# A change to a kernel

A Trainium2 kernel in raw Bass. Each change is traced through the code before it is run; then its result is given, and at the end why.

## The inputs

From the reference program:

~~~python
D_MODEL = 1024
BATCH = 1
SEQ = 1024
DEPTH = 1
D_MIX = D_MODEL
RET_HEADS = 8
RET_HEAD_DIM = 64
RET_WIDTH = RET_HEADS * RET_HEAD_DIM
RET_CHUNK = 128
ROPE_BASE = 10000.0
DSA_HEADS = 8
DSA_HEAD_DIM = 64
DSA_WIDTH = DSA_HEADS * DSA_HEAD_DIM
DSA_LATENT = 128
IDX_HEADS = 8
IDX_DIM = 64
IDX_TOPK_MAX = 256
Q_BLOCK = 128
PLE_DIM = 256
D_FF = -(-8 * D_MODEL // (3 * 256)) * 256
EPS = 1e-6
IN_COLS = 4 * RET_WIDTH + DSA_WIDTH + DSA_LATENT + IDX_HEADS * IDX_DIM + IDX_DIM + IDX_HEADS
kernel_name = "hymba_style_retention_dsa_hybrid"
_drawn_inputs = setup_inputs
def setup_inputs(seed: int = 0) -> dict:
    key = jax.random.key(seed)
    ks = jax.random.split(key, 24)
    f32 = jnp.float32
    def nrm(k, shape, fan_in):
        return jax.random.normal(k, shape, f32) * (fan_in ** -0.5)
    def gain(k, shape):
        return 1.0 + 0.02 * jax.random.normal(k, shape, f32)
    def bias(k, shape):
        return 0.02 * jax.random.normal(k, shape, f32)
    L = DEPTH
    x = jax.random.normal(ks[0], (BATCH, SEQ, D_MODEL), f32)
    p = jax.random.normal(ks[1], (DEPTH, BATCH, SEQ, PLE_DIM), f32)
    offsets = jax.random.randint(ks[2], (BATCH, 1), 0, 1024, dtype=jnp.int32)
    positions = offsets + jnp.arange(SEQ, dtype=jnp.int32)[None, :]
    return {
        "x": x,
        "p": p,
        "positions": positions,
        "pre_mix_g": gain(ks[3], (L, D_MODEL)),
        "w_in": nrm(ks[4], (L, D_MODEL, IN_COLS), D_MODEL),
        "ret_norm_g": gain(ks[5], (L, RET_HEADS, RET_HEAD_DIM)),
        "ret_norm_b": bias(ks[6], (L, RET_HEADS, RET_HEAD_DIM)),
        "kv_norm_g": gain(ks[7], (L, DSA_LATENT)),
        "idx_k_norm_g": gain(ks[8], (L, IDX_DIM)),
        "idx_k_norm_b": bias(ks[9], (L, IDX_DIM)),
        "w_uk": nrm(ks[10], (L, DSA_HEADS, DSA_HEAD_DIM, DSA_LATENT), DSA_HEAD_DIM),
        "w_uv": nrm(ks[11], (L, DSA_HEADS, DSA_LATENT, DSA_HEAD_DIM), DSA_LATENT),
        "w_out": nrm(ks[12], (L, D_MIX, D_MODEL), D_MIX),
        "post_mix_g": gain(ks[13], (L, D_MODEL)),
        "pre_ffn_g": gain(ks[14], (L, D_MODEL)),
        "w_ffn_gate": nrm(ks[15], (L, D_MODEL, D_FF), D_MODEL),
        "w_ffn_up": nrm(ks[16], (L, D_MODEL, D_FF), D_MODEL),
        "w_ffn_down": nrm(ks[17], (L, D_FF, D_MODEL), D_FF),
        "post_ffn_g": gain(ks[18], (L, D_MODEL)),
        "w_ple_up": nrm(ks[19], (L, PLE_DIM, D_MODEL), PLE_DIM),
        "w_ple_gate": nrm(ks[20], (L, D_MODEL, D_MODEL), D_MODEL),
        "ple_norm_g": gain(ks[21], (L, D_MODEL)),
    }
def setup_inputs(seed=0):
    import zlib
    import numpy as np
    out = dict(_drawn_inputs(seed))
    spreads = {}
    factors = {'ret_norm_g': 20.082,
     'ret_norm_b': 19.814,
     'kv_norm_g': 5.943,
     'idx_k_norm_g': 3.347,
     'idx_k_norm_b': 3.91,
     'post_mix_g': 3.679,
     'pre_ffn_g': 3.819,
     'post_ffn_g': 19.524,
     'ple_norm_g': 23.85}
    for name, (base, spread) in spreads.items():
        noise = np.random.default_rng([zlib.crc32(name.encode()), seed]).standard_normal(out[name].shape)
        drawn = base * np.exp(spread * noise) if base else spread * noise
        out[name] = __import__('jax').numpy.asarray(drawn.astype(out[name].dtype))
    for name, factor in factors.items():
        out[name] = (out[name] * factor).astype(out[name].dtype)
    return out
~~~

## The kernel

This version passes the check below. Parts that the changes do not touch are left out, as marked.

~~~python
from contextlib import ExitStack
import numpy as np
import concourse.bass as bass
from concourse import mybir
F32 = mybir.dt.float32
F32R = mybir.dt.float32r
I32 = mybir.dt.int32
ALU = mybir.AluOpType
ACT = mybir.ActivationFunctionType
AX = mybir.AxisListType
P = 128
S = 1024
D = 1024
RT = S // P
KT = D // P
H = 8
HD = 64
NP = H // 2
# ... lines 19 to 42 left out
    return np.tile(inv_freq, (P, 1)), np.eye(P, dtype=np.float32), scales
# ... lines 44 to 48 left out
def build(nc, x, p, positions, pre_mix_g, w_in, ret_norm_g, ret_norm_b, kv_norm_g, idx_k_norm_g,
# ... lines 50 to 55 left out
    def sb(name, shape, at, dt=F32):
        return nc.alloc_sbuf_tensor_at(name, shape, dt, offset=base + int(at * kb))
# ... lines 58 to 75 left out
    at = 0
# ... lines 77 to 82 left out
    XTH = sb("xth", [P, KT, S], 12, F32R)
    XTL = sb("xtl", [P, KT, S], 44, F32R)
# ... lines 85 to 89 left out
    QW = S - B0 * P
    QS = sb("qs", [P, H, QW], 148, F32R)
    AQ = sb("aq", [P, NP, S], 148)
    CKVT = sb("ckvt", [P, S], 164)
    CKV = sb("ckv", [P, RT, P], 8)
    sc_off = [sum(range(B0 + 1, b + 1)) * P for b in range(B0, RT)]
    SC = [sb(f"sc{b}", [P, (b + 1) * P], 176 + sc_off[b - B0] * 4 / kb) for b in range(B0, RT)]
    GIN = sb("gin", [P, D], 176)
    ANG = sb("ang", [P, RT, 32], 180)
    ANK = sb("ank", [P, RT, 32], 181)
    ANR = sb("anr", [P, RT, 32], 182)
    NTMP = sb("ntmp", [P, RT, P], 176)
    NXM = sb("nxm", [P, RT, HD], 184)
    KN = sb("kn", [P, RT, P], 186)
    KH = sb("kh", [P, S], 192.5, F32R)
    KL = sb("kl", [P, S], 196.5, F32R)
    AC = sb("ac", [P, RT, SMALL], 200.5)
    STG = [sb(f"stg{i}", [P, RW], 200.5 + 2.5 * i) for i in range(2)]
    RT1 = sb("rt1", [P, 256], 205.5)
    RP = [sb(f"rp{i}", [P, RT, RW], 108 + 20 * i) for i in range(2)]
    QKT = [sb("qkt0", [P, RT, 256], 60), sb("qkt1", [P, RT, 256], 24)]
    ST = [sb(f"st{i}", [P, 256], 36 + i) for i in range(3)]
    RST = [sb("rst0", [P, RT, P], 72), sb("rst1", [P, RT, P], 54)]
    O = [sb(f"o{i}", [P, RT, P], a) for i, a in enumerate((42, 46, 164))]
    SGR = [sb("sgr0", [P, RT, P], 50), sb("sgr1", [P, RT, P], 172)]
    PT1 = sb("pt1", [P, RT, P], 20)
    Y = sb("y", [P, RT, P], 12)
    RG = sb("rg", [P, 512], 16)
    RB = sb("rb", [P, 512], 18)
    YRT = [sb(f"yrt{i}", [P, S], a) for i, a in enumerate((168, 192.5, 196.5, 200.5))]
    WO = sb("wo", [P, NP, D], 92)
    WOR = sb("wor", [P, NP, D], 76)
    WOL = sb("wol", [P, NP, D], 76, F32R)
    WOH = sb("woh", [P, NP, D], 92, F32R)
    YRL = [sb(f"yrl{i}", [P, S], a, F32R) for i, a in enumerate((168, 192.5, 196.5, 200.5))]
    YRH = [sb(f"yrh{i}", [P, S], a, F32R) for i, a in enumerate((32, 68, 116, 120))]
    WUK = sb("wuk", [P, H, 2, HD], 112)
    KEYS_HI = [sb(f"keys_hi{h}", [P, S], a, F32R) for h, a in enumerate((172, 80, 76, 84, 88, 108, 140, 200.5))]
    KEYS_LO = [sb(f"keys_lo{m}", [P, S], a, F32R) for m, a in enumerate((168, 192.5, 196.5, 64))]
    WUV = sb("wuv", [P, H, P], 68)
    FTR = sb("ftr", [P, KT, S], 12)
    XR = [sb(f"xr{i}", [P, D], 44 + 4 * i) for i in range(2)]
# ... lines 132 to 137 stand in the diff
    YD = sb("yd", [P, 512], 132)
    YDT = sb("ydt", [P, NP, P], 134)
    MXS = sb("mxs", [P, D], 136)
    FN = sb("fn", [P, D], 2)
    JB = sb("jb", [P, D], 205.5, mybir.dt.bfloat16)
    MXA = sb("mxa", [P, D], 144)
    M0S = [sb(f"m0s{i}", [P, D], a) for i, a in enumerate((136, 144))]
    FTH = [sb(f"fth{i}", [P, KT, 512], a, F32R) for i, a in enumerate((148, 44))]
    FTL = sb("ftl", [P, KT, S], 12, F32R)
    WR0 = [sb(f"wrf{j}", [P, KT, P], a) for j, a in enumerate((72, 80))]
    RAWS = [sb(f"raws{i}", [P, 2, KT, P], a) for i, a in enumerate((60, 164))]
    WH = [sb(f"wh{i}", [P, 2, KT, P], 172 + 16 * i, F32R) for i in range(2)]
    WL = [sb(f"wl{i}", [P, 2, KT, P], 180 + 16 * i, F32R) for i in range(2)]
    SG = [sb("sg0", [P, 512], 204), sb("sg1", [P, 512], 10)]
    GH = [sb(f"gh{i}", [P, KT, P], a, F32R) for i, a in enumerate((68, 108))]
    GL = [sb(f"gl{i}", [P, KT, P], a, F32R) for i, a in enumerate((60, 164))]
    UH = [sb(f"uh{i}", [P, 4, P], a, F32R) for i, a in enumerate((72, 136))]
    UL = [sb(f"ul{i}", [P, 4, P], a, F32R) for i, a in enumerate((66, 170))]
    SS = [sb(f"ss{i}", [P, 4, 4, P], a) for i, a in enumerate((2, 188))]
    SSL = [sb(f"ssl{i}", [P, 4, 4, P], a, F32R) for i, a in enumerate((2, 188))]
    SSH = [sb(f"ssh{i}", [P, 4, 4, P], a, F32R) for i, a in enumerate((172, 196))]
    T_AT = {1: (76, 100), 2: (92, 120), 3: (84, 112), 4: (128, 140)}
    TS = {i: sb(f"ts{i}", [P, 4, 512], a[0]) for i, a in T_AT.items()}
    TL = {i: sb(f"tl{i}", [P, 4, 512], a[0], F32R) for i, a in T_AT.items()}
    TH = {i: sb(f"th{i}", [P, 4, 512], a[1], F32R) for i, a in T_AT.items()}
    S1B = sb("s1b", [P, 512], 44)
    U2B = sb("u2b", [P, 512], 48)
    U3B = sb("u3b", [P, 512], 138)
    HBP = [sb(f"hbp{i}", [P, 2, 512], a) for i, a in enumerate((136, 108))]
    HBX = sb("hbx", [P, 4, S], 12)
    HB = [[HBX[:, 2 * j:2 * j + 2, 512:S] for j in range(2)],
          [sb(f"hb{j}", [P, 2, 512], 180 + 4 * j)[:, :, :] for j in range(2)]]
    WT = {b: sb(f"wt{b}", [P, 512], a) for b, a in ((11, 10), (12, 46), (21, 50), (22, 74))}
    RING = ((60, 62, 64, 66), (172, 174, 176, 178), (2, 4, 6, 8), (68, 70, 72, 168), (188, 190, 192, 194),
            (196, 198, 200, 202))
    RWA = [sb(f"ra{i}", [P, 512], a[0]) for i, a in enumerate(RING)]
    RWB = [sb(f"rb{i}", [P, 512], a[1]) for i, a in enumerate(RING)]
    AL = [sb(f"al{i}", [P, 512], a[0], F32R) for i, a in enumerate(RING)]
    BL = [sb(f"bl{i}", [P, 512], a[1], F32R) for i, a in enumerate(RING)]
    AH = [sb(f"ah{i}", [P, 512], a[2], F32R) for i, a in enumerate(RING)]
    BH = [sb(f"bh{i}", [P, 512], a[3], F32R) for i, a in enumerate(RING)]
    FO = sb("fo", [P, 2, RT, 512], 12)
    FO0 = sb("fo0", [P, RT, 512], 28)
    FO1 = sb("fo1", [P, RT, 512], 12)
    WG = sb("wg", [P, KT, 2, D], 76, F32R)
    WGR = sb("wgr", [P, KT, 2, D], 76)
    WUR = sb("wur", [P, 2, D], 156)
    WUH = sb("wuh", [P, 2, D], 148, F32R)
    WUL = sb("wul", [P, 2, D], 156, F32R)
    PTR = sb("ptr", [P, 2, S], 180)
    PTH = sb("pth", [P, 2, S], 44, F32R)
    PTL = sb("ptl", [P, 2, S], 52, F32R)
    XS = [[sb(f"xs{i}{j}", [P, 512], a) for j, a in enumerate(b)] for i, b in enumerate(((164, 166), (10, 74)))]
    X2H = [sb(f"x2h{i}", [P, KT, P], a, F32R) for i, a in enumerate((180, 196))]
    X2L = [sb(f"x2l{i}", [P, KT, P], a, F32R) for i, a in enumerate((184, 200))]
    GPF2 = sb("gpf2", [P, D], 140)
    GPL = sb("gpl", [P, D], 144)
    UG = [sb("ug0", [P, D], 60), sb("ug1", [P, D], 64)]
    UU = [sb("uu0", [P, D], 172), sb("uu1", [P, D], 176)]
    SGG = sb("sgg", [P, D], 2)
    JK2 = sb("jk2", [P, 512], 204)
# ... lines 199 to 204 stand in the diff
        v_link p_link v_nrm p_nrs t_nt a_nt t_ix a_rl v_acc p_caus v_mask p_tri p_rot
        t_rb a_rb t_sc a_st p_st t_ro a_o a_silu p_zero v_lnv p_lnr v_y t_yr a_yrt
        t_lg v_lm a_ex t_tp a_tp t_pv a_ots t_ms a_ms v_ms a_mss p_mr x1_made a_fss p_fr fn_made
        a_fth v_ftl v_ts v_tl v_ws v_hs v_wt move_wt a_gh v_gl t_gu a_sg v_ht a_dhh v_dhl t_dn a_fo v_fo
        a_wgh v_wgl a_pth v_ptl a_sqs v_wv p_wr v_x2 t_x2 a_x2h v_x2l t_gt t_em a_sig v_u v_uv p_ur
        v_out load_tab load_pos load_const load_gin load_gain load_wuk load_wo
        load_retg load_pn t_kb a_qhi p_gm st_x1 t_m0 a_m0 mix_sum load_mx p_yl v_yl v_wol a_yrh""".split()
    s = {n: sem(n) for n in names}
    load_x = [sem(f"load_x{i}") for i in range(RT)]
    load_raw = [sem(f"load_raw{i}") for i in range(4)]
    load_w0 = [sem(f"load_w0{i}") for i in range(2)]
    st_ret = [sem(f"st_ret{i}") for i in range(2)]
    st_m0 = [sem(f"st_m0{i}") for i in range(2)]
    st_out = [sem(f"st_out{i}") for i in range(2)]
    load_rp = [[sem(f"load_rp{i}{h}") for h in "ab"] for i in range(2)]
    load_xr = [sem(f"load_xr{i}") for i in range(2)]
    load_wr = [sem(f"load_wr{i}") for i in range(2)]
    load_dr = [sem(f"load_dr{i}") for i in range(6)]
    st_h = [sem(f"st_h{i}") for i in range(2)]
    load_wg = [sem(f"load_wg{i}") for i in range(2)]
    load_xs = [sem(f"load_xs{i}") for i in range(2)]
    NCH = 7
    block = ctx.enter_context(nc.Block())
    def pair(j, n=1024):
        return PS[:, 1024 * j:1024 * j + n]
    def raw_slot(n):
        return n if n < KT else n % 4
    def raw_count(n):
        return 16 * ((n - KT) // 4 + 1)
    def width(c):
        return SMALL if c == 0 else 512
    def unit_width(g):
        return 512 - B0 * P if KT <= g < KT + 4 else width(g // KT)
    IX0, ITEMS, PER = 2 * KT, (RT - B0) * H, 3
    def items(g):
        return range(max(0, (g - IX0) * PER), min(ITEMS, (g - IX0 + 1) * PER)) if g >= IX0 else range(0)
    EARLY, BETWEEN, AHEAD_ROUNDS, MIX_ROUNDS = 28, (2, 0, 0, 2), 7, 14
# ... lines 242 to 250 left out
    HALF = (slice(0, HD), slice(HD, P))
    def query_cols(g):
        return slice(0, 512 - B0 * P) if g < KT + 4 else slice(512 - B0 * P, S - B0 * P)
# ... lines 254 to 358 left out
    def _(sp):
# ... lines 360 to 398 left out
        row_gain(KVG, kv_norm_g, "load_const")
        row_gain(IKG, idx_k_norm_g, "load_const")
        row_gain(IKB, idx_k_norm_b, "load_const")
        for g in range(-4, LAST):
            if g + 12 < LAST:
                proj_weights(g + 12)
            if 0 <= g - 17 < NP * RT:
                store_retention(g - 17)
        sp.wait_ge(s["t_unit"], 6 * RT)
        for hp in range(NP):
            for i in range(2):
                sp.wait_ge(st_ret[i], 16 * 4 * (hp + 1))
            if hp == 1:
                sp.wait_ge(s["t_unit"], LAST)
                for dst, g in ((RG, ret_norm_g), (RB, ret_norm_b)):
                    sp.dma_start(dst[:, :], g[0:1].rearrange("a h d -> a (h d)").to_broadcast([P, 512]))\
                      .then_inc(s["load_retg"], 16)
            for half in range(2):
                rows = slice(half * RT // 2, (half + 1) * RT // 2)
                if hp >= 2:
                    sp.wait_ge(s["a_silu"], hp - 1)
                    sp.wait_ge(s["t_ro"], RT * (hp - 2) + (half + 1) * RT // 2)
                sp.dma_start(RP[hp % 2][:, rows, :], ret_dram[hp].rearrange("(r p) c -> p r c", p=P)[:, rows, :])\
                  .then_inc(load_rp[hp % 2][half], 16)
            if hp == 1:
                sp.dma_start(WOR[:, :, :], w_out[0].rearrange("(k p) d -> p k d", p=P)[:, 0:NP, :])\
                  .then_inc(s["load_wo"], 16)
        sp.wait_ge(s["t_ro"], RT * (NP - 1))
        sp.wait_ge(s["a_silu"], NP - 1)
        for j in range(2):
            sp.dma_start(WUK[:, :, j, :], w_uk[0].rearrange("h c d -> c h d")).then_inc(s["load_wuk"], 16)
        sp.wait_ge(s["v_y"], NP)
        row_gain(GPO, post_mix_g, "load_gain")
        row_gain(GPF, pre_ffn_g, "load_gain")
        for b in range(2):
            sp.dma_start(XR[b][:, :], x_t[:, b, :]).then_inc(load_xr[b], 16)
        for b in range(RT):
# ... lines 436 to 442 stand in the diff
        for i in range(2):
            sp.wait_ge(st_m0[i], 16 * RT // 2)
        def load_mix(b):
            sp.dma_start(MXS[:, :], mix_dram[b * P:(b + 1) * P, :]).then_inc(s["load_mx"], 16)
        load_mix(0)
        def gate_up(g):
            for j, w in enumerate((w_ffn_gate, w_ffn_up)):
                src = w[0].rearrange("(k p) f -> p k f", p=P)[:, :, tile_of(g) * P:(tile_of(g) + 1) * P]
                sp.dma_start(RAWS[g % 2][:, j, :, :], src).then_inc(load_wr[g % 2], 16)
        for b in range(RT):
            if b == RT - 2:
                sp.wait_ge(s["t_lg"], (RT - 1) * H + 2)
                for j, w in enumerate((w_ffn_gate, w_ffn_up)):
                    sp.dma_start(WR0[j][:, :, :], w[0].rearrange("(k p) f -> p k f", p=P)[:, :, 0:P])\
                      .then_inc(load_wr[0], 16)
            if b == RT - 1:
                sp.wait_ge(s["t_tp"], tp_at[("tr", STEPS - 1)] + 1)
                gate_up(1)
            if b + 1 < RT:
                sp.wait_ge(s["a_mss"], b + 1)
                sp.wait_ge(s["p_gm"], b + 1)
                load_mix(b + 1)
            sp.wait_ge(s["x1_made"], b + 1)
            sp.dma_start(x1_dram[b * P:(b + 1) * P, :], XR[b % 2][:, :]).then_inc(s["st_x1"], 16)
            if b + 2 < RT:
                sp.wait_ge(s["st_x1"], 16 * (b + 1))
                sp.wait_ge(s["a_fss"], b + 1)
                sp.wait_ge(s["fn_made"], b + 1)
                sp.dma_start(XR[b % 2][:, :], x_t[:, b + 2, :]).then_inc(load_xr[b % 2], 16)
        sp.wait_ge(s["t_ms"], len(ms_use))
        sp.wait_ge(s["v_lm"], STEPS)
        sp.wait_ge(s["t_pv"], STEPS)
        gate_up(2)
        sp.wait_ge(s["v_gl"], 2)
        gate_up(3)
        def load_down_blocks(phi):
            before = WT_ORDER.index(phi)
# ... lines 480 to 555 left out
    def _(pe):
# ... lines 557 to 580 left out
        def indexer_scores(n):
# ... lines 582 to 586 left out
            keys = (b + 1) * P
            for k0 in range(0, keys, 512):
                k1 = min(k0 + 512, keys)
                for key in (KH, KL):
                    m = pe.matmul(pair(1 + n % 2)[:, k0:k1], QS[:, h, (b - B0) * P:(b - B0 + 1) * P], key[:, k0:k1],
# ... lines 592 to 659 left out
        def ret_out(n):
            hp, r = divmod(n, RT)
            pe.wait_ge(s["p_st"], n + 1)
            if n == 0:
                pe.wait_ge(s["p_zero"], 4)
# ... lines 665 to 681 left out
            if n + RAHEAD < NP * RT:
                pair_bank(n + RAHEAD)
            if n < NP * RT:
                scores(n)
            if n >= RO_LAG:
                ret_out(n - RO_LAG)
            if ret_pair_due(n) is not None:
                ret_transpose(ret_pair_due(n))
        def tp_free(use):
            if tp_at[use] >= 1:
                pe.wait_ge(s["a_tp"], tp_at[use])
        def ms_free(use):
            a, v = ms_read(ms_at[use])
            if a:
                pe.wait_ge(s["a_ms"], a)
            if v:
                pe.wait_ge(s["v_ms"], v)
        def head_keys(h):
            if h == 0:
                pe.wait_ge(s["load_wuk"], 16 * 2)
                pe.wait_ge(s["a_nt"], 1)
            if h < 4:
                pe.wait_ge(s["a_m0"], RT // 2 + h + 1)
            else:
                pe.wait_ge(s["v_kl"], 1 + 1 + (0, 2, 1, 4)[h - 4])
            for k0 in range(0, S, 512):
                m = pe.matmul(pair(KEYS_PAIR[h])[:, k0:k0 + 512], WUK[:, h, :, :].rearrange("p j d -> p (j d)"),
                              CKVT[:, k0:k0 + 512], start=True, stop=True)
            m.then_inc(s["t_kb"], 1)
        def logits(t):
            b, h = divmod(t, H)
            if h == 0:
                pe.wait_ge(s["v_qlo"], KT + b + 1)
            if t < 3:
                pe.wait_ge(s["v_kl"], 1 + (4, 6, 8)[t])
            if 2 <= t < H:
# ... lines 718 to 729 stand in the diff
            tp_free(("tr", t))
            pe.wait_ge(s["a_ex"], t + 1)
            for j in range(b + 1):
                m = pe.transpose(pair(2)[:, j * P:(j + 1) * P], LM[t % 3][:, j * P:(j + 1) * P], ID)
            m.then_inc(s["t_tp"], 1)
        def prob_values(t):
            b, h = divmod(t, H)
            pe.wait_ge(s["a_tp"], tp_at[("tr", t)] + 1)
            if t % 4 == 0 and t >= 4:
                pe.wait_ge(s["a_ots"], t // 4)
            for j in range(b + 1):
                m = pe.matmul(bank(6)[:, (h % 4) * P:(h % 4 + 1) * P], CKV[:, j, :], PT[t % 2][:, j * P:(j + 1) * P],
                              start=(j == 0), stop=(j == b))
            m.then_inc(s["t_pv"], 1)
        def head_values(g):
            pe.wait_ge(s["a_ots"], g + 1)
            if g == 0:
                pe.wait_ge(s["load_wuk"], 16 * (2 + H))
            ms_free(("y", g))
            for hh in range(4):
                m = pe.matmul(bank(7)[:, hh // 2 * P:(hh // 2 + 1) * P], OTS[g % 2][:, hh * P:(hh + 1) * P],
                              WUV[:, 4 * (g % 2) + hh, :], start=(hh % 2 == 0), stop=(hh % 2 == 1))
            m.then_inc(s["t_ms"], 1)
        def y_transposes(b):
            ms_free(("yt", b))
            for k in range(NP):
                m = pe.transpose(bank(7)[:, k * P:(k + 1) * P], YD[:, k * P:(k + 1) * P], ID)
            m.then_inc(s["t_ms"], 1)
        def pair_outputs_transposes(hp):
            pe.wait_ge(s["v_y"], hp + 1)
            if hp == NP - 2:
                pe.wait_ge(s["a_st"], NP * RT)
            else:
                pe.wait_ge(s["a_nt"], 1)
            for r in range(RT):
                m = pe.transpose(pair(YR_PAIR[hp])[:, r * P:(r + 1) * P], Y[:, r, :], ID)
# ... lines 766 to 840 left out
        def product_operands(g, m):
            slot = g % 2
            k0, k1 = slice(0, 4), slice(4, KT)
            r1, r2 = slice(0, 512), slice(512, S)
            if m == 1:
                return GH[slot][:, k0, :], GL[slot][:, k0, :], FTH[0][:, k0, :], FTL[:, k0, r1]
            if m == 2:
                return GH[slot][:, k1, :], GL[slot][:, k1, :], FTH[0][:, k1, :], FTL[:, k1, r1]
            if m == 3:
                return SSH[slot][:, 3, :, :], SSL[slot][:, 3, :, :], FTH[1][:, k1, :], FTL[:, k1, r2]
# ... lines 851 to 893 left out
        for t in range(STEPS + TAIL):
# ... lines 895 to 908 left out
            if t == STEPS + 7:
                pe.wait_ge(s["v_lm"], STEPS)
# ... lines 911 to 1010 left out
    def _(act):
        sc = nc.scalar
# ... lines 1013 to 1022 left out
        def x_hi(r):
            act.wait_ge(s["t_xt"], r + 1)
            sc.copy(XTH[:, :, r * P:(r + 1) * P], pair(1 + r % 2).rearrange("p (k c) -> p k c", k=KT))\
              .then_inc(s["a_xh"], 1)
        def w_hi(n):
# ... lines 1028 to 1035 left out
            sc.copy(WBH[c % 2][:, k, 0:w], RAW[raw_slot(n)][:, 0:w]).then_inc(s["a_whi"], 1)
        def evacuate(g):
# ... lines 1038 to 1041 left out
            if c == 1:
                for h, j in enumerate(HALF):
                    ins = sc.copy(QS[j, 2 * m + h, query_cols(g)], bank(g % 2, unit_width(g))[j, :])
            elif c == 6:
                ins = sc.copy(AQ[:, m, half * 512:(half + 1) * 512], o)
            elif c == 0:
                ins = sc.copy(AC[:, u, :], o[:, 0:SMALL])
            else:
                n, hp = g - 2 * KT, c - 2
                if n == 0:
                    act.wait_ge(s["p_zero"], 2)
# ... lines 1053 to 1060 left out
                sc.copy(v01, o[:, 2 * P:3 * P].rearrange("p (h c) -> p h c", h=2))
                ins = sc.copy(STG[n % 2][:, RG_:RG_ + P], o[:, 3 * P:4 * P])
# ... lines 1063 to 1076 left out
        for g in range(KT, 2 * KT):
# ... lines 1078 to 1083 left out
            if g == KEYS_AT:
                act.wait_ge(s["t_nt"], 1)
                sc.copy(KH[:, :], pair(1)).then_inc(s["a_kh"], 1)
# ... lines 1087 to 1096 left out
        def read_pair_bank(n):
            hp, r = divmod(n, RT)
            act.wait_ge(s["t_rb"], n + 1)
            if r == 0 and hp < 2:
                act.wait_ge(s["p_zero"], 3 + hp)
            if r == 0 and hp >= 2:
                act.wait_ge(s["t_ro"], RT * (hp - 1))
            ins = sc.copy(QKT[hp % 2][:, r, :], bank(n % 2, 2 * P))
            if r < RT - 1:
                for h, j in enumerate(HALF):
                    ins = sc.copy(RST[hp % 2][j, r + 1, j], bank(7, P)[j, j])
            ins.then_inc(s["a_rb"], 1)
        def read_scores(n):
# ... lines 1110 to 1114 left out
            sc.copy(ST[n % 3][:, :].rearrange("p (h i) -> p h i", h=2), src).then_inc(s["a_st"], 1)
        def read_out(n):
# ... lines 1117 to 1120 left out
            sc.copy(O[hp % 3][:, r, :], bank(6, P)).then_inc(s["a_o"], 1)
# ... lines 1122 to 1126 left out
            sc.activation(SGR[hp % 2][:, :, :], RP[hp % 2][:, :, RG_:RG_ + P], ACT.Silu).then_inc(s["a_silu"], 1)
        def read_ret(hp):
            if hp == 0:
                for i in range(2):
                    act.wait_ge(st_ret[i], 16 * 4 * NP)
            act.wait_ge(s["t_yr"], hp + 1)
            if hp < NP - 1:
                sc.copy(YRT[hp][:, :], pair(YR_PAIR[hp])).then_inc(s["a_yrt"], 1)
                act.wait_ge(s["a_yrt"], hp + 1)
                sc.copy(YRH[hp][:, :], YRT[hp][:, :]).then_inc(s["a_yrh"], 1)
                return
            for half in range(2):
                act.wait_ge(s["t_yr"], NP + half)
                rs = slice(half * 512, (half + 1) * 512)
                sc.copy(YRH[hp][:, rs], pair(YR_PAIR[hp])[:, rs]).then_inc(s["a_yrt"], 1)
        def out_weights_hi(k):
            act.wait_ge(s["load_wo"], 16)
            sc.copy(WOH[:, k, :], WOR[:, k, :]).then_inc(s["a_whi"], 1)
        for n in range(RAHEAD):
            read_pair_bank(n)
        for n in range(NP * RT + RO_LAG):
            if n + RAHEAD < NP * RT:
                read_pair_bank(n + RAHEAD)
            if n < NP * RT:
                read_scores(n)
            if n >= RO_LAG:
                read_out(n - RO_LAG)
            if n % RT == (2 if n < 2 * RT else 6):
                ret_gate(n // RT)
            if n in WO_HI_AT:
                out_weights_hi(WO_HI_AT.index(n))
            if ret_pair_due(n) is not None:
                read_ret(ret_pair_due(n))
        def query_hi(b):
            if b == 0:
                act.wait_ge(s["a_ev"], LAST)
                act.wait_ge(s["t_ro"], RT * (NP - 1))
# ... lines 1164 to 1172 stand in the diff
                act.wait_ge(s["t_m0"], RT)
                act.wait_ge(s["v_y"], NP)
            sc.mul(KEYS_HI[h][:, :], pair(KEYS_PAIR[h]), HD ** -0.5).then_inc(s["a_kh"], 1)
        def exponent(t):
            b, h = divmod(t, H)
            keys = (b + 1) * P
            act.wait_ge(s["v_lm"], t + 1)
            if h == 0 and b >= 2:
                act.wait_ge(s["v_ms"], 2 * (b - 1))
            c = (b % 2) * H + h
            sc.activation(LM[t % 3][:, 0:keys], LM[t % 3][:, 0:keys], ACT.Exp, scale=-1.0,
                          bias=cols["nmax"][:, t % 4:t % 4 + 1], accum_out=cols["sum"][:, c:c + 1])\
              .then_inc(s["a_ex"], 1)
        def read_probs(t):
            keys = (t // H + 1) * P
            act.wait_ge(s["t_tp"], tp_at[("tr", t)] + 1)
            if t >= 2:
                act.wait_ge(s["t_pv"], t - 1)
            sc.copy(PT[t % 2][:, 0:keys], pair(2, keys)).then_inc(s["a_tp"], 1)
        def read_latent(g):
            act.wait_ge(s["t_pv"], 4 * (g + 1))
            if g >= 2:
                act.wait_ge(s["t_ms"], ms_at[("y", g - 2)] + 1)
            sc.copy(OTS[g % 2][:, :], bank(6)).then_inc(s["a_ots"], 1)
        def read_y(b):
            act.wait_ge(s["t_ms"], ms_at[("yt", b)] + 1)
            if b >= 1:
                act.wait_ge(s["t_tp"], tp_at[("mx", b - 1)] + 1)
            sc.copy(YDT[:, :, :], bank(7).rearrange("p (k c) -> p k c", k=NP)).then_inc(s["a_ms"], 1)
        def read_mix(b):
            act.wait_ge(s["t_tp"], tp_at[("mx", b)] + 1)
            if b >= 1:
                act.wait_ge(s["x1_made"], b)
            else:
                act.wait_ge(st_m0[1], 16 * RT // 2)
            sc.copy(MXA[:, :], pair(2)).then_inc(s["a_tp"], 1)
        def mix_square(b):
# ... lines 1210 to 1218 left out
        def read_ffn_rows(b):
            act.wait_ge(s["t_tp"], tp_at[("ft", b)] + 1)
            sc.copy(FTR[:, :, b * P:(b + 1) * P], pair(FT_PAIR[b]).rearrange("p (k c) -> p k c", k=KT)).then_inc(s["a_tp"], 1)
        def rows_hi(half, k):
            sc.copy(FTH[half][:, k, :], FTR[:, k, half * 512:(half + 1) * 512]).then_inc(s["a_fth"], 1)
        def second_gate_hi():
            act.wait_ge(load_wr[1], 32)
            act.wait_ge(s["v_lm"], STEPS)
            sc.copy(WH[1][:, :, :, :], RAWS[1][:, :, :, :]).then_inc(s["a_gh"], 1)
        def sum_rows_hi(i):
# ... lines 1229 to 1235 left out
            sc.copy(TH[i][:, :, :], TS[i][:, :, :]).then_inc(s["a_fth"], 1)
        def weights_hi(g, part):
            slot = g % 2
            if part == 0:
# ... lines 1240 to 1247 left out
                sc.copy(GH[slot][:, :, :], RAWS[slot][:, 0, :, :]).then_inc(s["a_gh"], 1)
            elif part == 1:
# ... lines 1250 to 1254 left out
                sc.copy(SSH[slot][:, :, :, :], SS[slot][:, :, :, :]).then_inc(s["a_gh"], 1)
            else:
# ... lines 1257 to 1261 left out
                else:
                    act.wait_ge(s["t_gu"], gu_at(g - 2, 4))
                sc.copy(UH[slot][:, :, :], RAWS[slot][:, 1, 4:KT, :]).then_inc(s["a_gh"], 1)
        def silu_gate(f, half):
            n = PROLOGUE.index((f, half))
            act.wait_ge(s["t_gu"], n + 1)
            if n in (1, 3):
                act.wait_ge(s["v_ht"], n)
            sc.activation(SG[half][:, :], bank(4 * f + 2 * half), ACT.Silu).then_inc(s["a_sg"], 1)
        def first_term(g):
            act.wait_ge(s["t_gu"], gu_at(g, 1))
            if g > G0:
                act.wait_ge(s["v_ht"], ev_at[("c21", g - 1)])
            sc.copy(S1B[:, :], bank(g % 2)).then_inc(s["a_sg"], 1)
        def silu_first(g):
            act.wait_ge(s["t_gu"], gu_at(g, 2))
            act.wait_ge(s["v_ht"], ev_at[("h1", g - 1)] if g > G0 else 4)
            sc.activation(SG[0][:, :], bank(g % 2), ACT.Silu).then_inc(s["a_sg"], 1)
        def silu_second(g):
            act.wait_ge(s["v_ht"], ev_at[("c12", g)])
            sc.activation(U2B[:, :], U2B[:, :], ACT.Silu).then_inc(s["a_sg"], 1)
        def first_gate_hi(j):
            act.wait_ge(load_wr[0], 32)
            ins = sc.copy(WH[0][:, j, :, :], WR0[j][:, :, :])
            if j == 1:
                ins.then_inc(s["a_gh"], 1)
        def read_retention_mix(b):
            act.wait_ge(s["t_m0"], b + 1)
            if b >= 2:
                act.wait_ge(st_m0[b % 2], 16 * (b // 2))
            sc.copy(M0S[b % 2][:, :], pair(MIX_PAIR[b])).then_inc(s["a_m0"], 1)
        act.wait_ge(s["t_nt"], 2)
        act.wait_ge(s["v_y"], NP - 1)
        sc.copy(CKVT[:, :], pair(0)).then_inc(s["a_nt"], 1)
        read_ret(NP - 2)
        read_ret(NP - 1)
        query_hi(0)
# ... lines 1299 to 1304 stand in the diff
                mix_square(at_block(t, 8))
            if t == STEPS + 7:
                second_gate_hi()
            if at_late(t, SQ_LAG - 1 if t < STEPS else SQ_LAG) is not None:
                ffn_square(at_late(t, SQ_LAG - 1 if t < STEPS else SQ_LAG))
            if 1 <= t <= STEPS:
                exponent(t - 1)
            if at_block(t, 7) is not None:
                read_mix(at_block(t, 7))
            if 2 <= t <= STEPS + 1:
                read_probs(t - 2)
            if at_block(t, 6) is not None:
                read_y(at_block(t, 6))
            if at_half(t, 3) is not None:
                read_latent(at_half(t, 3))
            if t % H == 4 and t // H + 1 < RT:
                query_hi(t // H + 1)
            if at_late(t, FT_LAG) is not None:
                read_ffn_rows(at_late(t, FT_LAG))
                if t == STEPS + FT_LAG - 1:
                    silu_gate(0, 0)
            if STEPS - H <= t < STEPS:
                if t == STEPS - H:
                    act.wait_ge(s["a_tp"], tp_at[("ft", RT // 2 - 1)] + 1)
                    act.wait_ge(s["v_qlo"], KT + RT)
                rows_hi(0, t - (STEPS - H))
                if t >= STEPS - 2:
                    first_gate_hi(t - (STEPS - 2))
        for k in range(KT):
            if k == 0:
                act.wait_ge(s["st_x1"], 16 * RT)
                act.wait_ge(s["fn_made"], RT)
                act.wait_ge(s["a_tp"], len(tp_use))
            rows_hi(1, k)
        sum_rows_hi(1)
        sum_rows_hi(2)
        silu_gate(1, 0)
# ... lines 1342 to 1348 left out
        def down_hi(n):
# ... lines 1350 to 1358 left out
            sc.copy(AH[i][:, :], RWA[i][:, :]).then_inc(s["a_dhh"], 1)
            sc.copy(BH[i][:, :], RWB[i][:, :]).then_inc(s["a_dhh"], 1)
# ... lines 1361 to 1411 left out
        def read_product(m, r):
# ... lines 1413 to 1415 left out
            sc.copy(FO[:, 0, 4 + r if m == 1 else r, :], bank(r)).then_inc(s["a_fo"], 1)
        def x2_hi(i):
# ... lines 1418 to 1422 left out
            sc.copy(X2H[i % 2][:, :, :], pair(2 + i % 2).rearrange("p (k c) -> p k c", k=KT)).then_inc(s["a_x2h"], 1)
        for n in range(4, DSTEPS):
# ... lines 1425 to 1429 left out
            if n == 10:
                act.wait_ge(load_wg[0], 16)
                sc.copy(WUH[:, :, :], WUR[:, :, :]).then_inc(s["a_wgh"], 1)
            if n in (14, 15):
                act.wait_ge(s["load_pn"], 16)
                act.wait_ge(s["move_wt"], wt_stored(FH - 2))
                sc.copy(PTH[:, n - 14, :], PTR[:, n - 14, :]).then_inc(s["a_pth"], 1)
# ... lines 1437 to 1445 left out
            if n - 3 in GATE_STEP:
                k = GATE_STEP.index(n - 3)
                act.wait_ge(load_wg[k % 2], 16 * (k // 2 + 2 - k % 2))
                sc.copy(WG[:, k, 0, :], WGR[:, k, 1, :]).then_inc(s["a_wgh"], 1)
# ... lines 1450 to 1474 left out
    def _(dve):
# ... lines 1476 to 1492 left out
        def query_lo(g):
            dve.wait_ge(s["a_ev"], g + 1)
            for h, (j, i) in enumerate(zip(HALF, HALF[::-1])):
# ... lines 1496 to 1669 left out
        def query_parts(b):
            dve.wait_ge(s["a_qhi"], b + 1)
            q = QST[b % 2][:, :, :].rearrange("p (m h) c -> p m h c", h=2)
            for h, (j, i) in enumerate(zip(HALF, HALF[::-1])):
                ins = v.tensor_tensor(q[i, :, h, :], AQ[j, :, b * P:(b + 1) * P], q[j, :, h, :].bitcast(F32), ALU.subtract)
            ins.then_inc(s["v_qlo"], 1)
        def head_keys_lo(h):
            dve.wait_ge(s["a_kh"], 1 + h + 1)
            j = HALF[h % 2]
            v.scalar_tensor_tensor(KEYS_LO[h // 2][j, :], pair(KEYS_PAIR[h])[j, :], HD ** -0.5,
# ... lines 1680 to 1686 left out
        def mask_logits(t):
            b, h = divmod(t, H)
            keys = (b + 1) * P
# ... lines 1690 to 1694 left out
            mask = SC[b - B0][:, :] if b >= B0 else TRI[:, 2 * P - keys:2 * P]
# ... lines 1696 to 1698 left out
            v.tensor_tensor_reduce(LM[t % 3][:, 0:keys], pair(t % 2, keys), mask, -1.0, 3.0e38, ALU.add, ALU.min,
                                   cols["nmax"][:, t % 4:t % 4 + 1]).then_inc(s["v_lm"], 1)
# ... lines 1701 to 2076 left out
    def _(pool):
        g_ = nc.gpsimd
# ... lines 2079 to 2083 left out
        def rsqrt(dst, src):
            n = src.shape[1]
            return g_.tensor_tensor(dst, src, cols["half"][:, 0:n], ALU.pow)
        def w_lo(n):
# ... lines 2088 to 2090 left out
            g_.tensor_tensor(WBL[c % 2][:, k, 0:w], RAW[raw_slot(n)][:, 0:w], WBH[c % 2][:, k, 0:w].bitcast(F32),
                             ALU.subtract).then_inc(s["p_wlo"], 1)
        link(g_.memset(cols["half"], -0.5))
# ... lines 2094 to 2105 left out
        link(g_.memset(TRI[:, :], 0.0))
        g_.affine_select(out=TRI[:, P:2 * P], in_=TRI[:, P:2 * P], compare_op=ALU.is_ge, fill=MASKED, base=0,
# ... lines 2108 to 2114 left out
        for i in range(2):
            g_.memset(STG[i][:, RV:RG_], 0.0).then_inc(s["p_zero"], 1)
        def causal(b):
            pool.wait_ge(s["v_acc"], H * (b - B0 + 1))
            diag = SC[b - B0][:, b * P:(b + 1) * P]
            g_.affine_select(out=diag, in_=diag, compare_op=ALU.is_ge, fill=NONCAUSAL if b > B0 else -NONCAUSAL, base=0,
                             pattern=[[-1, P]], channel_multiplier=1).then_inc(s["p_caus"], 1)
        def rotate(n):
# ... lines 2123 to 2132 left out
            sin4 = SIN[:, r, :].unsqueeze(1).to_broadcast([P, 4, 32])
            g_.tensor_tensor(RT1[:, :].rearrange("p (g c) -> p g c", c=32), x8, cos8, ALU.mult)
            g_.tensor_tensor(b4[:, :, 0, :], x4[:, :, 1, :], sin4, ALU.mult)
            link(g_.tensor_tensor(b4[:, :, 1, :], x4[:, :, 0, :], sin4, ALU.mult))
            g_.tensor_tensor(x4[:, :, 0, :], a4[:, :, 0, :], b4[:, :, 0, :], ALU.subtract)
            g_.tensor_tensor(x4[:, :, 1, :], a4[:, :, 1, :], b4[:, :, 1, :], ALU.add).then_inc(s["p_rot"], 1)
        for g in range(2 * KT, LAST):
            if g + KT < LAST:
                w_lo(g + KT)
            if g < 6 * KT:
                rotate(g - 2 * KT)
            for n in items(g):
                if n % H == H - 1:
                    causal(B0 + n // H)
        def causal_scores(n):
            pool.wait_ge(s["a_st"], n + 1)
            st = ST[n % 3][:, :].rearrange("p (h i) -> p h i", h=2)
            g_.affine_select(out=st, in_=st, compare_op=ALU.is_ge, fill=0.0, base=0,
                             pattern=[[0, 2], [1, P]], channel_multiplier=-1).then_inc(s["p_st"], 1)
        def ret_lo(hp, half):
            pool.wait_ge(s["a_yrh"], hp + 1)
            rs = slice(half * 512, (half + 1) * 512)
            g_.tensor_tensor(YRL[hp][:, rs], YRT[hp][:, rs], YRH[hp][:, rs].bitcast(F32), ALU.subtract)\
              .then_inc(s["p_yl"], 1)
        pool.wait_ge(s["t_unit"], LAST)
        for i in range(2):
            g_.memset(RST[i][:, :, :], 0.0).then_inc(s["p_zero"], 1)
        for n in range(NP * RT):
            hp, r = divmod(n, RT)
            causal_scores(n)
            if r == 5 and hp >= 1:
                pool.wait_ge(s["v_lnv"], hp)
                rsqrt(cols["rsn"], cols["vn"]).then_inc(s["p_lnr"], 1)
            if n in YR_LO_AT:
                ret_lo(*divmod(YR_LO_AT.index(n), 2))
        for half in range(2):
# ... lines 2169 to 2176 stand in the diff
            made[0] += 1
            pool.wait_ge(s["p_link"], made[0])
            return rsqrt(cols[dst][:, b:b + 1], cols[v][:, b:b + 1])
        for b in range(RT):
            xr = XR[b % 2][:, :]
            if b < RT - 1:
                pool.wait_ge(s["a_tp"], tp_at[("mx", b)] + 1)
                pool.wait_ge(s["load_mx"], 16 * (b + 1))
                if b == 0:
                    pool.wait_ge(s["load_gain"], 32)
                g_.tensor_tensor(MXS[:, :], MXA[:, :], MXS[:, :], ALU.add).then_inc(s["mix_sum"], 1)
                pool.wait_ge(s["mix_sum"], b + 1)
                g_.tensor_tensor(MXA[:, :], MXS[:, :], GPO[:, :], ALU.mult).then_inc(s["p_gm"], 1)
            pool.wait_ge(s["a_mss"], b + 1)
            row_scale("rsm", "vm", "ssm", b).then_inc(s["p_mr"], 1)
            if b < RT - 1:
                pool.wait_ge(s["p_mr"], b + 1)
                pool.wait_ge(s["p_gm"], b + 1)
                link(g_.tensor_scalar(MXA[:, :], MXA[:, :], cols["rsm"][:, b:b + 1], 1.0, ALU.mult, ALU.mult))
                pool.wait_ge(load_xr[b % 2], 16 * (b // 2 + 1))
                g_.tensor_tensor(xr, xr, MXA[:, :], ALU.add).then_inc(s["x1_made"], 1)
                pool.wait_ge(s["x1_made"], b + 1)
                if b >= 1:
                    pool.wait_ge(s["t_tp"], tp_at[("ft", b - 1)] + 1)
                link(g_.tensor_tensor(FN[:, :], xr, GPF[:, :], ALU.mult))
            pool.wait_ge(s["a_fss"], b + 1)
            row_scale("rsf", "vf", "ssf", b).then_inc(s["p_fr"], 1)
            if b < RT - 1:
# ... lines 2205 to 2210 stand in the diff
            rsqrt(SMF[:, 24 + r:25 + r], SMF[:, 16 + r:17 + r]).then_inc(s["p_wr"], 1)
        for i in range(4):
            out_rsqrt(i)
        for i in range(RT):
            pool.wait_ge(s["v_uv"], i + 1)
            r = ROWS_IN_TURN[i]
            rsqrt(SMF[:, 48 + r:49 + r], SMF[:, 40 + r:41 + r]).then_inc(s["p_ur"], 1)
            if i + 4 < RT:
                out_rsqrt(i + 4)
    ctx.close()
_INS = ["x", "p", "positions", "pre_mix_g", "w_in", "ret_norm_g", "ret_norm_b", "kv_norm_g", "idx_k_norm_g",
        "idx_k_norm_b", "w_uk", "w_uv", "w_out", "post_mix_g", "pre_ffn_g", "w_ffn_gate", "w_ffn_up",
        "w_ffn_down", "post_ffn_g", "w_ple_up", "w_ple_gate", "ple_norm_g"]
def kernel(**inputs):
    import concourse.bacc as bacc
    from concourse.bass_utils import run_bass_kernel_spmd
    nc = bacc.Bacc("TRN2", target_bir_lowering=False, num_devices=1)
    arrays, args = {}, []
    inv_freq, small, scales = shape_tables()
    for name, a in [(n, inputs[n]) for n in _INS] + [("inv_freq", inv_freq), ("small_tab", small), ("scale_tab", scales)]:
        if name in ("p", "w_uk"):
            a = np.swapaxes(a, 2, 3)
        a = np.ascontiguousarray(a)
        arrays[f"in_{name}"] = a
        args.append(nc.dram_tensor(f"in_{name}", a.shape, mybir.dt.from_np(a.dtype), kind="ExternalInput").ap())
    args.append(nc.dram_tensor("out_0", (1, S, D), F32, kind="ExternalOutput").ap())
    args.append(nc.dram_tensor("x1_rows", (S, D), F32, kind="Internal").ap())
    args.append(nc.dram_tensor("ret_rows", (NP, S, RW), F32, kind="Internal").ap())
    args.append(nc.dram_tensor("hidden_rows", (FT, P, 2, S // 2), F32, kind="Internal").ap())
    args.append(nc.dram_tensor("hidden_sums", (FT // 2, 2, P, 2, S // 2), F32, kind="Internal").ap())
    args.append(nc.dram_tensor("down_sums", (FT // 2, 4, P, D // 2), F32, kind="Internal").ap())
    args.append(nc.dram_tensor("mix_rows", (S, D), F32, kind="Internal").ap())
    build(nc, *args)
    r = run_bass_kernel_spmd(nc, [arrays], core_ids=[0])
    return r.results[0]["out_0"]
~~~

## The check

Each version is built for the chip and then run in the instruction-level simulator with its race detector on. The run must end, and the outputs must be finite and agree with the reference within bounds. A version can fail by a data race, a semaphore race, a deadlock, NaN or inf, wrong values, a read of memory that it has not written, or a refusal by the build. The simulator fills memory that was never written with NaN and refuses most reads of bytes that still belong to an earlier tile. The race detector takes semaphore waits and drains, with what follows from them, as order. Queue order serves between TensorE's matmuls and transposes, except in the row-tile case below; on another engine it does not order a compute instruction's write after an earlier compute instruction's read, whatever the distance. It also counts as data races, when nothing orders them, two engines on one PSUM bank and 32-partition quadrant, reads included; two matmuls from different row tiles of one tiling mode into one bank and quadrant; and two Pool instructions in which different Q7 cores both read or both write the same 16 partitions, the cores being counted from each operand's start partition. A wait on an engine's compute instruction covers its earlier compute instructions. Most reads of SBUF or PSUM bytes last written under another tensor's name are refused, padding included.

## Change 1, to the kernel above

~~~diff
--- before.py
+++ after.py
@@ -132,6 +132,8 @@
     GPO = sb("gpo", [P, D], 52)
     GPF = sb("gpf", [P, D], 56)
     QST = [sb(f"qst{i}", [P, H, P], a, F32R) for i, a in enumerate((72, 60))]
+    FTRZ = sb("ftrz", [P, KT, S], 12, F32R)
+    QZ_LAST = sb("qz_last", [P, H, P], 176, F32R)
     LM = [sb(f"lm{i}", [P, S], a) for i, a in enumerate((112, 116, 164))]
     PT = [sb(f"pt{i}", [P, S], 120 + 4 * i) for i in range(2)]
     OTS = [sb(f"ots{i}", [P, 512], 128 + 2 * i) for i in range(2)]
@@ -199,6 +201,11 @@
     JF = sb("jf", [P, D], 6)
     SMF = sb("smf", [P, 64], 206.25)
     PS = ctx.enter_context(nc.psum_tensor("ps", [P, 8 * 512], F32))
+    def query_zeros(b):
+        if b == RT - 1:
+            return QZ_LAST[:, :, :]
+        c = RT - 1 - b % 2
+        return FTRZ[:, :, c * P:(c + 1) * P]
     def bank(i, n=512):
         return PS[:, 512 * i:512 * i + n]
     names = """a_sq v_var p_rs v_xn t_xt a_xh v_xl v_ang a_trig a_whi v_qlo a_kh v_kl p_wlo t_unit a_ev
@@ -436,7 +443,7 @@
             sp.wait_ge(s["a_m0"], b + 1)
             sp.dma_start(mix_dram[b * P:(b + 1) * P, :], M0S[b % 2][:, :]).then_inc(st_m0[b % 2], 16)
         sp.dma_start(WO[:, :, :], w_out[0].rearrange("(k p) d -> p k d", p=P)[:, NP:KT, :]).then_inc(s["load_wo"], 16)
-        sp.wait_ge(s["p_zero"], 5)
+        sp.wait_ge(s["p_zero"], 6)
         for h in range(H):
             j = HD * (h % 2)
             sp.dma_start(WUV[:, h, j:j + HD], w_uv[0, h]).then_inc(s["load_wuk"], 16)
@@ -718,12 +725,13 @@
                 keep_clock(7, 12 if t == 2 else 3)
             if t >= 2:
                 pe.wait_ge(s["v_lm"], t - 1)
-            keys, j = (b + 1) * P, HALF[h % 2]
+            keys = (b + 1) * P
+            qz = query_zeros(b)
             for k0 in range(0, keys, 512):
                 k1 = min(k0 + 512, keys)
                 o = pair(t % 2)[:, k0:k1]
                 pe.matmul(o, QST[b % 2][:, h, :], KEYS_HI[h][:, k0:k1], start=True, stop=False)
-                m = pe.matmul(o, QST[b % 2][j, h, :], KEYS_LO[h // 2][j, k0:k1], start=False, stop=True)
+                m = pe.matmul(o, qz[:, h, :], KEYS_LO[h // 2][:, k0:k1], start=False, stop=True)
             m.then_inc(s["t_lg"], 1)
         def prob_transposes(t):
             b = t // H
@@ -1164,9 +1172,16 @@
             if b >= 2:
                 act.wait_ge(s["t_lg"], H * (b - 1))
             q = QST[b % 2][:, :, :].rearrange("p (m h) c -> p m h c", h=2)
+            if b >= 1:
+                query_hi_alone(b)
             for h, j in enumerate(HALF):
                 ins = sc.copy(q[j, :, h, :], AQ[j, :, b * P:(b + 1) * P])
             ins.then_inc(s["a_qhi"], 1)
+        def query_hi_alone(b):
+            act.wait_ge(s["p_zero"], 5 if b == 0 else 7 if b < RT - 1 else 8)
+            q = query_zeros(b).rearrange("p (m h) c -> p m h c", h=2)
+            for h, j in enumerate(HALF):
+                sc.copy(q[j, :, h, :], AQ[j, :, b * P:(b + 1) * P])
         def head_keys_hi(h):
             act.wait_ge(s["t_kb"], h + 1)
             if h == 0:
@@ -1299,6 +1314,8 @@
         for b in range(RT):
             read_retention_mix(b)
         for h in range(H):
+            if h == 3:
+                query_hi_alone(0)
             head_keys_hi(h)
         for t in range(STEPS + TAIL):
             if at_block(t, 8) is not None:
@@ -2169,8 +2186,12 @@
             ret_lo(NP - 2, half)
         pool.wait_ge(s["v_lnv"], NP)
         rsqrt(cols["rsn"], cols["vn"]).then_inc(s["p_lnr"], 1)
+        def clear_queries(b):
+            g_.memset(query_zeros(b).bitcast(F32), 0.0).then_inc(s["p_zero"], 1)
         pool.wait_ge(s["t_m0"], RT)
+        clear_queries(0)
         g_.memset(WUV[:, :, :], 0.0).then_inc(s["p_zero"], 1)
+        clear_queries(1)
         def row_scale(dst, v, ss, b):
             g_.tensor_scalar(cols[v][:, b:b + 1], cols[ss][:, b:b + 1], 1.0 / D, EPS, ALU.mult, ALU.add)\
               .then_inc(s["p_link"], 1)
@@ -2205,6 +2226,9 @@
                 pool.wait_ge(s["p_fr"], b + 1)
                 g_.tensor_scalar(FN[:, :], FN[:, :], cols["rsf"][:, b:b + 1], 1.0, ALU.mult, ALU.mult)\
                   .then_inc(s["fn_made"], 1)
+            if b == 3:
+                pool.wait_ge(s["v_lm"], H * 5)
+                clear_queries(RT - 1)
         def out_rsqrt(i):
             r = ROWS_IN_TURN[i]
             pool.wait_ge(s["v_wv"], i + 1)
~~~

### Trace

**1. Hunks, in order.**
- Names: `FTRZ` [P,8,1024] F32R at 12 to 44 KB, and `QZ_LAST` [P,8,128] F32R at 176 to 180 KB.
- `query_zeros(b)`: `QZ_LAST` for b=7; otherwise column block 7 (even b) or 6 (odd b) of `FTRZ`.
- SP: the wait before the WUV loads goes from `p_zero` 5 to 6.
- PE `logits`: the second matmul takes all 128 rows of `qz[:, h, :]` and `KEYS_LO[h // 2]`.
- ACT: `query_hi_alone(b)` is added, called inside `query_hi` for b>=1 and at h==3 of the keys loop for b=0.
- Pool: `clear_queries(0)`, the WUV memset, `clear_queries(1)`, then `clear_queries(7)` after block 3.

**2. Is the arithmetic the same?** The old second product used 64 rows: the high query of head h on half j, times the low keys on half j. ACT copies `AQ[j, ...]` to `q[j, :, h, :]`, so head 2m+h has its query on half h only. The memset leaves the other half zero, and no printed ACT write touches it. Blocks 0, 2, 4, 6 reuse column 7 and rewrite the same halves, so the zeros survive. The full product equals the old one as long as the other half of `KEYS_LO` is finite.

**3. Is the other half of `KEYS_LO` written in time?** `KEYS_LO[0]` is filled by low keys 0 (half 0) and 1 (half 1), and logits(0) now reads both. It waits `v_kl` >= 1+4 = 5. `head_keys_lo(h)` waits `a_kh` >= h+2, and the PE waits 2, 4, 3, 6 for heads 4 to 7 fit increments in head order, so 5 covers heads 0 to 3. t=1 waits 7 (heads 0 to 5) and t=2 waits 9 (all). Each pair is complete before its first read. The increment itself is on an omitted line.

**4. `p_zero` by hand.** STG gives 2 and RST gives 4. After `t_m0` reaches 8: clear(0)=5, WUV=6, clear(1)=7; the last clear gives 8. SP's 6 covers WUV. ACT waits 5 for b=0, 7 for b=1..6 and 8 for b=7. All increments come from Pool in program order, and the values match.

**5. What does the FTRZ memset overwrite?** Column 6 or 7 of eight 4 KB rows spans pieces of 12 to 44 KB. Earlier tenants are XTH over the whole range, then Y at 12, RG and RB at 16 and 18, PT1 at 20, QKT1 at 24, YRH[0] at 32, ST at 36 and O[0] at 42. YRH[0] feeds the retention mix matmuls and `t_m0` >= 8 ends them. Y is read by transposes, themselves behind `v_y`, before the last of those matmuls; ST, QKT and O end earlier in that chain. This place holds.

**6. FTRZ against FTR.** `read_ffn_rows(b)` writes only column block b. Column 6 is last read for queries at block 5 (t=47), column 7 at block 6 (t=55). Rows 6 and 7 come from blocks whose probability work follows t=55. `rows_hi(0, ...)` at t=56..63 reads columns 0..511 only. The second half is read only in columns whose rows are already rewritten under FTR, so no foreign-name read arises there.

**7. Reuse by ACT.** For b=2, `act.wait_ge(s["t_lg"], H * (b - 1))` is 8: block 0's logits are finished before column 7 is rewritten. For b=6 it is 40, covering block 4. For b=1, column 6 has only the memset before it, covered by 7.

**8. Do the copies reach PE?** For b>=1 they precede the instruction incrementing `a_qhi`; `query_parts(b)` waits for that, and logits waits `v_qlo` >= KT+b+1. For b=0 the copies follow `a_qhi`=1, which does not cover them. They stand before `head_keys_hi(3)`, whose increment makes `a_kh` 5 (`KH` gave 1). `head_keys_lo(3)` waits 5 and makes `v_kl` 5, which logits(0) waits for. That closes b=0.

**9. QZ_LAST against SC.** The index top-k of 256 suggests B0=2. Then SC2 is at 176 to 177.5, SC3 at 177.5 to 179.5, and SC4 at 179.5 to 182. The memset covers SC2, SC3 and the start of SC4. The last SC4 reader is `mask_logits(39)`, and Pool waits `v_lm` >= 40. SC5 starts at 182. `KEYS_HI[0]` ends at 176.

**10. Can the last clear deadlock?** ACT's `query_hi(7)` is at t=52 and waits `p_zero` 8. Pool needs `a_fss` 4 and `v_lm` 40. Mask 39 does not depend on t=52 work. At t=56 ACT already waits on FFN rows 3 being read, by its own earlier instruction, so block 3's squares precede that. The exact SQ_LAG is omitted; read_mix(3) falls around t=38, leaving about 14 iterations. Nothing printed closes a cycle.

**11. Next tenant of 176 to 180.** `WH[0]` is 172 to 180, and `first_gate_hi(1)` writes 176 to 180 at ACT iteration 63. Logits(63) reads `QZ_LAST[:, 7, :]`. Are they ordered? `exponent(62)` gives only `v_lm` 63, hence logits(62). `load_wr[0]` stands behind a wait for `t_lg` 58, which does not cover logits(63). But ACT also ran `read_probs(61)` in that iteration, waiting for `prob_transposes(61)`. That transpose needs exponent(61), issued by ACT at iteration 62, so it fits PE iteration 63. If logits(63) is issued first in that iteration, the transpose's increment covers it; matmuls complete in program order. The three-slot LM ring and the two-step ACT lag fit this, but the PE loop body is omitted. It is the thinnest order in the change.

**12. Operand rules.** The memset is an SBUF write by Pool through an F32 view with a 4-byte dtype; both Pool memsets span partitions 0..127, so the cores match. The matmul has K=128, M=128 and N<=512 in one bank, with F32R on both operands. Zero has the same bits either way. The Trainium skill does not say whether a builder check on rounded F32R producers objects to the F32 view; that remains a small risk. The old 64-row second matmul becomes a full one, so both matmuls of the group use one row tile.

**13. Weighing.** Counts, zeros, the b=0 hand-over and SC reuse hold. The riskiest access is `first_gate_hi(1)` over `QZ_LAST`, apparently closed by `act.wait_ge(s["t_tp"], tp_at[("tr", t)] + 1)` in `read_probs(61)`. A race there would be the first failure if logits(63) were issued later; a refusal of the F32 memset comes next. The forecast is a pass.

Verdict before the run: it passes the check (chance of passing: 75 in 100).

### Result

The version passed the check. It also gave the right result on a Trainium2 chip.

## Why change 1 passed

A near version failed with a data race:

~~~text
RaceCondition: Serialization hazard (Pool instruction with Q7 core 0 writing SBUF partitions 64-79 then Pool instruction with Q7 core 4 writing SBUF partitions 64-79): the earlier instruction is Pool instruction #286 and engine Pool is only synchronized with Pool instructions through #285 when the current instruction issues; two Q7 cores both reading, or both writing, the same 16 SBUF partitions at the same time can corrupt data and hang the Pool engine (seen on trn2 hardware). Make the Pool engine wait for the earlier instruction's completion before it issues the current one.
Earlier instruction:
[cut]
~~~

From that version to this one:

~~~diff
--- before.py
+++ after.py
@@ -2188,8 +2188,5 @@
         rsqrt(cols["rsn"], cols["vn"]).then_inc(s["p_lnr"], 1)
         def clear_queries(b):
-            q = query_zeros(b).rearrange("p (m h) c -> p m h c", h=2)
-            for h, i in enumerate(HALF[::-1]):
-                ins = g_.memset(q[i, :, h, :].bitcast(F32), 0.0)
-            ins.then_inc(s["p_zero"], 1)
+            g_.memset(query_zeros(b).bitcast(F32), 0.0).then_inc(s["p_zero"], 1)
         pool.wait_ge(s["t_m0"], RT)
         clear_queries(0)
~~~

The place most easily broken is the clearing of the zero-padded queries on Pool. `g_.memset(query_zeros(b).bitcast(F32), 0.0)` starts at partition 0 and covers all 128. It stands next to `g_.memset(WUV[:, :, :], 0.0)`, which has the same start, so each Q7 core writes the same 16 partitions in both, and no wait is needed between them.

The near version cleared only the unused half per head parity: `for h, i in enumerate(HALF[::-1])`. Its first memset started at partition 64, so core 0, counted from the operand's start, wrote 64-79. A following full-height write gives 64-79 to core 4. That is the message's pair. The later instruction is likely the WUV memset; the cut message does not name it. Only the last half-memset carried `then_inc`, and Pool waited for neither.

The deciding rule comes from the message and the stated check; the skill's GPSIMD page adds that consecutive Pool instructions are no barrier between cores.

Clearing both halves is harmless: ACT waits on `p_zero` (5, 7 or 8) before copying the used halves. `act.wait_ge(s["t_lg"], H * (b - 1))` guards each reuse of a column, and `a_kh` then `v_kl` carry block 0 to the matmul.

The trace in hindsight. Step 12 met the decisive risk: "both Pool memsets span partitions 0..127, so the cores match". It is terse, and step 13 ranked a different access as riskiest, but the reason is right. The numbers recount: `p_zero` 5, 6, 7, 8; `a_kh` 5 and `v_kl` 5 for head 3; `t_lg` 8 and 40; SC5 at 182 KB if B0 is 2.

Step 9 inferred B0. Step 10's "around t=38" and its 14 iterations are guesses from left-out helpers. Step 11 rests on the left-out PE loop order, step 3 partly on a left-out increment.

The pass settles for the checker that the F32 memset view is accepted, that Pool's last clear does not deadlock, and that no race is reported on `QZ_LAST` when `WH[0]` is written.

To carry over. When a change adds Pool memsets over half the partitions, count the Q7 cores from each operand's start partition and compare with the neighbouring Pool instructions; differing starts that put different cores on the same 16 partitions, both reading or both writing, need a wait for completion or an explicit drain, while full-height operands from partition 0 keep each core on its own 16.
